# A change to a kernel

A Trainium2 kernel in Tile. Each change is traced through the code before it is run; then its result is given, and at the end why.

## The inputs

From the reference program:

~~~python
D_MODEL = 1024
BATCH = 1
SEQ = 1024
DEPTH = 2
GRID_W = 64
CTX_LEN = 256
HEAD_DIM = 64
GLA_HEADS = 4
NA_HEADS = 6
SWA_HEADS = 6
SWA_KV_HEADS = 2
GLA_W = GLA_HEADS * HEAD_DIM
NA_W = NA_HEADS * HEAD_DIM
SWA_W = SWA_HEADS * HEAD_DIM
SWA_KV_W = SWA_KV_HEADS * HEAD_DIM
MIX_WIDTH = GLA_W + NA_W + SWA_W
GLA_RANK = 16
GLA_TAU = 16.0
GLA_CHUNK = 64
NA_KH = 8
NA_KW = 16
NA_QW = 16
NA_CB = NA_KW + NA_QW
SWA_WINDOW = 128
SWA_BLOCK = 128
ROPE_THETA = 10000.0
NORM_EPS = 1e-6
D_FF = -(-8 * D_MODEL // (3 * 256)) * 256
IN_SPLITS = (GLA_W, GLA_W, GLA_W, GLA_W, GLA_RANK, GLA_RANK, NA_W, NA_W, NA_W, SWA_W, SWA_KV_W, SWA_KV_W)
IN_WIDTH = sum(IN_SPLITS)
kernel_name = 'hybrid_parallel_head_groups_dit'
_drawn_inputs = setup_inputs
def setup_inputs(seed: int = 0) -> dict:
    key = jax.random.key(seed)
    ks = jax.random.split(key, 24)
    f32 = jnp.float32
    D = D_MODEL
    def nrm(k, shape, s):
        return jax.random.normal(k, shape, f32) * s
    return {
        'x': nrm(ks[0], (BATCH, SEQ, D), 1.0),
        'c': nrm(ks[1], (BATCH, D), 1.0),
        'ctx': nrm(ks[2], (BATCH, CTX_LEN, D), 1.0),
        'c_ctx': nrm(ks[3], (D,), 1.0),
        'w_mod': nrm(ks[4], (DEPTH, D, 6 * D), 0.5 * D ** -0.5),
        'b_mod': nrm(ks[5], (DEPTH, 6 * D), 0.02),
        'norm_mix': 1.0 + nrm(ks[6], (DEPTH, D), 0.05),
        'norm_ffn': 1.0 + nrm(ks[7], (DEPTH, D), 0.05),
        'w_in': nrm(ks[8], (DEPTH, D, IN_WIDTH), D ** -0.5),
        'gla_wa2_f': nrm(ks[9], (DEPTH, GLA_RANK, GLA_W), GLA_RANK ** -0.5),
        'gla_ba_f': nrm(ks[10], (DEPTH, GLA_W), 0.5),
        'gla_wa2_b': nrm(ks[11], (DEPTH, GLA_RANK, GLA_W), GLA_RANK ** -0.5),
        'gla_ba_b': nrm(ks[12], (DEPTH, GLA_W), 0.5),
        'gla_norm': 1.0 + nrm(ks[13], (DEPTH, GLA_W), 0.05),
        'na_rpb': nrm(ks[14], (DEPTH, NA_HEADS, 2 * NA_KH - 1, 2 * NA_KW - 1), 0.1),
        'swa_sink': nrm(ks[15], (DEPTH, SWA_HEADS), 0.5),
        'w_out': nrm(ks[16], (DEPTH, MIX_WIDTH, D), MIX_WIDTH ** -0.5),
        'w_gate': nrm(ks[17], (DEPTH, D, D_FF), D ** -0.5),
        'w_up': nrm(ks[18], (DEPTH, D, D_FF), D ** -0.5),
        'w_down': nrm(ks[19], (DEPTH, D_FF, D), D_FF ** -0.5),
        'final_norm': 1.0 + nrm(ks[20], (D,), 0.05),
    }
def setup_inputs(seed=0):
    import zlib
    import numpy as np
    out = dict(_drawn_inputs(seed))
    spreads = {}
    factors = {'norm_mix': 3.772,
     'gla_wa2_f': 3.36,
     'gla_wa2_b': 3.295,
     'gla_norm': 7.884,
     'na_rpb': 8.0,
     'swa_sink': 8.0,
     'norm_ffn': 6.167}
    for name, (base, spread) in spreads.items():
        noise = np.random.default_rng([zlib.crc32(name.encode()), seed]).standard_normal(out[name].shape)
        drawn = base * np.exp(spread * noise) if base else spread * noise
        out[name] = jnp.asarray(drawn.astype(out[name].dtype))
    for name, factor in factors.items():
        out[name] = (out[name] * factor).astype(out[name].dtype)
    return out
~~~

## The kernel

This version passes the check below. Parts that the changes do not touch are left out, as marked.

~~~python
import math
from contextlib import ExitStack
import numpy as np
import concourse.bass as bass
import concourse.tile as tile
from concourse import mybir
from concourse.masks import make_identity
from concourse._compat import with_exitstack
F32 = mybir.dt.float32
F32R = mybir.dt.float32r
I32 = mybir.dt.int32
AF = mybir.ActivationFunctionType
ALU = mybir.AluOpType
AX = mybir.AxisListType
# ... lines 15 to 17 left out
KD = 8
T = 1024
C = 256
N = T + C
DEPTH = 2
# ... lines 23 to 26 left out
B0, B1, BC = (0, 512), (512, 512), (1024, 256)
KR = (4, 16)
RP_H, RP_W = 23, 63
def host_constants():
    f = np.float32
    t = np.arange(T)
    row = (t // 64).astype(f)
# ... lines 34 to 76 left out
def hybrid_layers(ctx: ExitStack, tc: tile.TileContext, A, K, out):
    nc = tc.nc
    V, S, G, PE, SY = nc.vector, nc.scalar, nc.gpsimd, nc.tensor, nc.sync
    cst = ctx.enter_context(tc.tile_pool(name="cst", bufs=1))
    big = ctx.enter_context(tc.tile_pool(name="big", bufs=1))
    wp = ctx.enter_context(tc.tile_pool(name="wp", bufs=1))
    wk = ctx.enter_context(tc.tile_pool(name="wk", bufs=1))
    sm = ctx.enter_context(tc.tile_pool(name="sm", bufs=8))
    ps = ctx.enter_context(tc.tile_pool(name="ps", bufs=1, space=PSUM))
    dr = ctx.enter_context(tc.tile_pool(name="dr", bufs=1, space=DRAM))
    uid = [0]
    def nm(s):
        uid[0] += 1
        return f"{s}_{uid[0]}"
# ... lines 91 to 94 left out
    def t_w2(s, shape=(128, 512), dt=F32):
        return wk.tile(list(shape), dt, tag="w2", name=nm(s), bufs=6)
    def t_ev(s):
        return wk.tile([128, 512], F32, tag="ev", name=nm(s), bufs=3)
    def t_rt(s):
        return wk.tile([128, 112], F32, tag="rt", name=nm(s), bufs=2)
    def t_p(s):
        return wk.tile([128, 640], F32, tag="p5", name=nm(s), bufs=4)
    def p_a(s):
        return ps.tile([128, 512], F32, tag="pa", name=nm(s), bufs=2)
    def p_b(s):
        return ps.tile([128, 512], F32, tag="pb", name=nm(s), bufs=3)
    def p_c(s):
        return ps.tile([128, 512], F32, tag="pc", name=nm(s), bufs=3)
# ... lines 109 to 120 left out
    rows = t_w2("rows", (128, 128))
# ... lines 122 to 132 left out
    pv = cst.tile([128, 64], F32, name="pv")
    bmT = cst.tile([128, 96], F32, name="bmT")
# ... lines 135 to 137 left out
    sT = cst.tile([128, KD, 32], F32, name="sT")
# ... lines 139 to 151 left out
    modT = [cst.tile([128, 2, 48], F32, name=f"modT{l}") for l in range(DEPTH)]
    av = [cst.tile([128, 2, 2, 8], F32, name=f"av{l}") for l in range(DEPTH)]
# ... lines 154 to 159 left out
    xD = [dr.tile([128, KD, N], F32, name=f"xD{l}") for l in range(DEPTH)]
# ... lines 161 to 171 left out
    def t_raw(name, shape, dt=F32):
        return wp.tile(shape, dt, tag="wr", name=nm(name), bufs=2)
    def run(gen):
        for _ in gen:
            pass
    def merge(a, b, na, nb, drain=True):
        live = [True, True]
        while live[0] or (drain and live[1]):
# ... lines 180 to 192 left out
        h = wp.tile(shape, F32R, tag="wx", name=nm(name + "h"), bufs=8)
        S.activation(h, raw, AF.Copy)
        l = wp.tile(shape, F32R, tag="wx", name=nm(name + "l"), bufs=8)
# ... lines 196 to 218 left out
    def mod_vectors(l, w):
        for v in range(2):
            V.scalar_tensor_tensor(av[l][:, w, v], modT[l][:, v, 24 * w + 8:24 * w + 16], 1.0,
                                   pv[:, 16 + 16 * w + 8 * l:24 + 16 * w + 8 * l], ALU.add, ALU.mult)
    def modulation_first(l):
        acc = p_a("mod")
# ... lines 225 to 236 left out
        tp = p_a("modt")
# ... lines 238 to 246 left out
    def modulation(l, u0, u1, alloc, bank):
        def fetch(i):
            u, q = u0 + i // 4, i % 4
            if u == u1:
                return None
            rv = alloc().rearrange("p (k f) -> p k f", k=2)
            G.dma_start(rv, A["w_mod"][l, 256 * q:256 * q + 256, 512 * u:512 * u + 512]
                        .rearrange("(k p) f -> p k f", p=128))
            return rv
        ahead = fetch(0)
        yield
        for u in range(u0, u1):
            mac = wk.tile([128, 128], F32, tag="mac", name=nm("mac"), bufs=1)
            for q in range(4):
                rv, ahead = ahead, fetch(4 * (u - u0) + q + 1)
                acc = bank("mod")
                for k in range(2):
                    for j in range(4):
                        PE.matmul(acc[32 * j:32 * j + 32, 0:128], sT[:, 2 * q + k, :], rv[:, k, 128 * j:128 * j + 128],
                                  start=(k == 0), stop=(k == 1), tile_position=(0, 32 * j))
                if q == 0:
                    V.tensor_copy(mac, acc[:, 0:128])
                else:
                    V.tensor_tensor(mac, mac, acc[:, 0:128], ALU.add)
                yield
            tp = bank("modt")
            PE.transpose(tp[:, 0:128], mac, ident)
            for v in range(2):
                V.tensor_tensor(modT[l][:, v, 4 * u:4 * u + 4],
                                tp[:, 0:128].rearrange("p (j r) -> p j r", r=32)[:, :, v],
                                bmT[:, 48 * l + 4 * u:48 * l + 4 * u + 4], ALU.add)
            if u == 3 or u == 9:
                mod_vectors(l, u // 6)
            yield
    def square_sums(x, blks):
        ss = {}
        def add(k, blk):
# ... lines 284 to 295 left out
    def token_rstd(ss, n):
# ... lines 297 to 299 left out
        rq = small("rq", 8)
# ... lines 301 to 328 left out
    def block_rstd(ss, blk):
        rq = token_rstd(ss[blk[0]], blk[1])
# ... lines 331 to 382 left out
    def gla(l, hh, hl, ctx_out, before, given):
# ... lines 384 to 417 left out
        for o, n in blks:
            tp = p_b("zt")
# ... lines 420 to 454 left out
        def chain():
            state = [[None, None], [None, None]]
            for d, blk, visit in ((0, BC, 0), (1, BC, 1), (0, B0, 0), (1, B1, 0), (0, B1, 1), (1, B0, 1)):
                for p in range(2):
                    state[p][d] = yield from gla_block(l, p, d, blk, visit, qT[p], kT[p], oT[p], vtile,
                                                       state[p][d], ctx_out or blk is not BC)
        def finish():
            fb = blks if ctx_out else blks[1:]
            pb = p_b("gms")
            for p in range(2):
                for o, n in fb:
                    sq = t_w2("osq")
                    S.activation(sq[:, :n], oT[p][:, o:o + n], AF.Square)
                    for j in range(n // 128):
                        c = 2 * (10 * p + o // 128 + j)
                        PE.matmul(pb[:, c:c + 2], sq[:, 128 * j:128 * j + 128], bones, start=True, stop=True)
# ... lines 471 to 473 left out
            for p in range(2):
                gn = pv[:, 56 + 2 * l + p:57 + 2 * l + p]
                for o, n in fb:
                    nt, c = n // 128, 2 * (10 * p + o // 128)
                    sg = t_w2("sg")
                    SY.dma_start(sg[:, :n], sgD[l][p][:, o:o + n])
                    bc = t_w2("bc")
                    V.tensor_copy(bc[:, :n].rearrange("p (j c) -> p j c", c=64),
                                  fq[:, c:c + 2 * nt].unsqueeze(2).to_broadcast([128, 2 * nt, 64]))
                    tp = p_c("fqt")
                    for j in range(nt):
                        PE.transpose(tp[:, 128 * j:128 * j + 128], bc[:, 128 * j:128 * j + 128], ident)
                    ov = oT[p][:, o:o + n]
                    V.scalar_tensor_tensor(ov, ov, gn, tp[:, :n], ALU.mult, ALU.mult)
                    G.tensor_tensor(ov, ov, sg[:, :n], ALU.mult)
# ... lines 489 to 491 left out
    def gla_block(l, p, d, blk, visit, qT, kT, oT, vtile, st_in, full):
        o, n = blk
        nt, nch = n // 128, n // 64
        la = t_w2("lac")
        SY.dma_start(la[:, :n], laD[l][2 * p + d][:, o:o + n])
        bp = p_b("bp")
        for j in range(nt):
            PE.matmul(bp[:, j * 128:(j + 1) * 128], la[:, j * 128:(j + 1) * 128], tri[:, d, :], start=True, stop=True)
# ... lines 500 to 503 left out
        if full:
            qi, ki = t_w2("qi"), t_w2("ki")
            S.activation(qi[:, :n], bp[:, :n], AF.Exp, scale=1.0 / 16)
            V.tensor_tensor(qi[:, :n], qi[:, :n], qT[:, o:o + n], ALU.mult)
            S.activation(ki[:, :n], bp[:, :n], AF.Exp, scale=-1.0 / 16)
            V.tensor_tensor(ki[:, :n], ki[:, :n], kT[:, o:o + n], ALU.mult)
        bl = small("bl", 8)
        V.tensor_copy(bl[:, :nch], bv[:, :, last])
        ke = t_w2("ke")
        V.tensor_tensor(ke[:, :n].rearrange("p (a b) -> p a b", b=64),
                        bl[:, :nch].unsqueeze(2).to_broadcast([128, nch, 64]), bv, ALU.subtract)
        S.activation(ke[:, :n], ke[:, :n], AF.Exp, scale=1.0 / 16)
        V.tensor_tensor(ke[:, :n], ke[:, :n], kT[:, o:o + n], ALU.mult)
        yield
        tp = p_b("ket")
        for j in range(nt):
            PE.transpose(tp[:, j * 128:(j + 1) * 128], ke[:, j * 128:(j + 1) * 128], ident)
        kx = t_w2("kx")
        V.tensor_copy(kx[:, :n], tp[:, :n])
# ... lines 523 to 525 left out
        for c in range(nch):
            r = 64 * (c % 2)
            t = o // 128 + c // 2
            for h in range(2):
                PE.matmul(csv(c)[64 * h:64 * h + 64],
# ... lines 531 to 534 left out
        sx = wk.tile([128, 7, 64], F32, tag="sx", name=nm("sx"), bufs=2)
        st_out = wk.tile([128, 64], F32, tag="gst", name=nm("gst"), bufs=6)
        enter, cur = {}, st_in
        for i, c in enumerate(order):
            nxt = st_out if i == nch - 1 else sx[:, i, :]
            enter[c] = cur
            if cur is None:
                V.tensor_copy(nxt, csv(c))
            else:
                V.scalar_tensor_tensor(nxt, cur, dec[:, c:c + 1], csv(c), ALU.mult, ALU.add)
# ... lines 545 to 548 left out
        at = [p_c("at"), p_c("at")]
        for c in range(nch):
            for h in range(2):
                cv = slice(c * 64, (c + 1) * 64)
                PE.matmul(at[h][64 * (c % 2):64 * (c % 2) + 64, (c // 2) * 64:(c // 2) * 64 + 64],
# ... lines 554 to 557 left out
        def onto(h, c0, n, lhsT, rhs, row):
            PE.matmul(op[64 * h:64 * h + 64, c0:c0 + n], lhsT, rhs, start=first[h], stop=True,
                      tile_position=(row, 64 * h), skip_group_check=True)
            first[h] = False
        for c in range(nch):
            if enter[c] is not None:
# ... lines 564 to 567 left out
        for t0 in range(0, nt, 2):
            am = t_w2("am")
            G.memset(am, 0.0)
            for h in range(2):
                for r in range(2):
                    V.copy_predicated(
                        am[64 * r:64 * r + 64].rearrange("p (j h b) -> p h j b", h=2, b=128)[:, h, :, 64 * r:64 * r + 64],
                        tri[64 * r:64 * r + 64, d, 64 * r:64 * r + 64].bitcast(I32).unsqueeze(1).to_broadcast([64, 2, 64]),
# ... lines 576 to 585 left out
        V.tensor_tensor(oT[:, o:o + n], op[:, :n], oT[:, o:o + n], ALU.add)
        return st_out
    def store_parts(dst, src, o, n, scale, grid=False):
        hi, lo = t_ev("hi"), t_ev("lo")
        hr, lr = hi.bitcast(F32R), lo.bitcast(F32R)
        if grid:
            S.activation(hr.rearrange("p (n r c) -> p r n c", r=8, c=16),
                         src.rearrange("p (r n c) -> p r n c", n=4, c=16), AF.Copy, scale=scale)
            for i in range(4):
                lv, hv = [t[:, 128 * i:128 * i + 128].rearrange("p (r c) -> p r c", c=16) for t in (lr, hi)]
                V.scalar_tensor_tensor(lv, src.rearrange("p (r c) -> p r c", c=64)[:, :, 16 * i:16 * i + 16], scale, hv,
                                       ALU.mult, ALU.subtract)
        else:
            S.activation(hr[:, :n], src[:, :n], AF.Copy, scale=scale)
            V.scalar_tensor_tensor(lr[:, :n], src[:, :n], scale, hi[:, :n], ALU.mult, ALU.subtract)
        SY.dma_start(dst[0][:, o:o + n], hi[:, :n])
        SY.dma_start(dst[1][:, o:o + n], lo[:, :n])
    def swa_proj(l, hh, hl, ctx_out):
        w_in = A["w_in"][l]
        for g in range(2):
            ws = wtok(w_in, ((2208 + 192 * g, 192), (2592 + 64 * g, 64), (2720 + 64 * g, 64)), (2, 3) if g == 0 else ())
            for o, n in (BC, B0, B1):
                sts = []
                for j in range(n // 128):
                    t = o // 128 + j
                    pt = p_a("swp")
# ... lines 612 to 615 left out
                    st = t_p("swst")
                    with tc.high_priority(600):
                        tm = t_ev("swtm")
                        S.activation(tm[:, 256:320], pt[:, 256:320], AF.Copy)
                        SY.dma_start(vswD[l][t * 128:(t + 1) * 128, 64 * g:64 * g + 64], tm[:, 256:320])
                        if o < 1024:
# ... lines 622 to 624 left out
                            V.tensor_tensor(st[:, 0:256].rearrange("p (h c) -> p h c", c=32),
                                            pt[:, 0:256].rearrange("p (h c) -> p h c", c=32),
                                            rt[:, 0:32].unsqueeze(1).to_broadcast([128, 8, 32]), ALU.mult)
                            V.tensor_tensor(m4, rev(pt, 32, [[64, 4], [-32, 2], [1, 32]]),
                                            rt[:, 32:96].rearrange("p (a c) -> p a c", a=2).unsqueeze(1)
                                            .to_broadcast([128, 4, 2, 32]), ALU.mult)
                            G.tensor_tensor(st[:, 0:256], st[:, 0:256], tm[:, 0:256], ALU.add)
# ... lines 632 to 635 left out
                    sts.append(st)
                    yield
                for i in range(1 if o == 1024 and not ctx_out else 0, 2):
                    tt = p_a("tab")
                    for j, st in enumerate(sts):
                        PE.transpose(tt[:, j * 128:(j + 1) * 128], st[:, 128 * i:128 * i + 128], ident)
                    with tc.high_priority(600):
                        store_parts(swD[l][2 * g + i], tt, o, n, qsc if i else -0.125)
    def nv_proj(l, hh, hl):
        w_in = A["w_in"][l]
        ws = wtok(w_in, ((1824, 384),), (3,))
        for t in range(10):
            pt = p_a("nvp")
            proj_tok(ws, hh, hl, t, pt, 0, 384)
            ev = t_ev("nvev")
# ... lines 651 to 654 left out
    def nqk_proj(l, hh, hl, ctx_out):
        w_in = A["w_in"][l]
        for p in range(3):
            for qk in range(2):
                w = wcols(w_in, 1056 + 384 * qk + 128 * p)
                for blk in (BC, B0, B1):
                    o, n = blk
                    if blk is BC and qk == 0 and not ctx_out:
                        continue
                    pt = p_a("nqk")
                    proj_T(w, hh, hl, blk, pt)
                    store_parts(naD[l][2 * p + qk], pt, o, n, 1.0 if qk else -0.125, qk == 0 and blk is not BC)
# ... lines 667 to 678 left out
    def qk(dst, q, k, qs, ks):
        PE.matmul(dst, qs(q), ks(k[0]), start=True, stop=False)
        line[:] = [PE.matmul(dst, qs(q), ks(k[1]), start=False, stop=True)]
    def softmax_pair(nl, emit_loc, emit_ctx, bias, nsk, m, sums):
        sc = p_c("sc")
        pr = [t_p("P") if nsk is not None else wp.tile([128, 640], F32, tag="wx", name=nm("P"), bufs=8)
              for _ in range(2)]
# ... lines 686 to 688 left out
        for i in range(2 if nl else 0):
            sl.append(p_c("sl"))
            emit_loc(i, sl[i][:, 0:nl])
        for i in range(2):
            V.tensor_scalar(pr[i][:, nl:nl + 256], sc[:, i * 256:(i + 1) * 256], 1.0,
                            BIG if nsk is None else nsk[:, i:i + 1], ALU.mult, ALU.min, accum_out=m[:, i:i + 1])
            if nl:
                V.tensor_tensor_reduce(out=pr[i][:, 0:nl], in0=sl[i][:, 0:nl], in1=bias(i), scale=1.0,
                                       scalar=m[:, i:i + 1], op0=ALU.add, op1=ALU.min, accum_out=m[:, i:i + 1])
        for i in range(2):
            P = pr[i][:, 0:nl + 256]
            exps[:] = [S.activation(P, P, AF.Exp, bias=m[:, i:i + 1], scale=-1.0, accum_out=sums[:, i:i + 1])]
        return pr
    exps, line = [], []
# ... lines 703 to 707 left out
    def turn_pair(pr, nck, banks):
        res = []
        for g, c in enumerate(range(0, nck, 2)):
            w = min(2, nck - c)
            tp = banks[g]("ptp")
            for cc in range(w):
                for i in range(2):
                    line[:] = [PE.transpose(tp[:, (cc * 2 + i) * 128:(cc * 2 + i + 1) * 128],
                                            pr[i][:, (c + cc) * 128:(c + cc + 1) * 128], ident)]
            pT = t_w2("pT")
            if c >= 2:
                S.activation(pT[:, :w * 256], tp[:, :w * 256], AF.Copy)
            else:
                V.tensor_copy(pT[:, :w * 256], tp[:, :w * 256])
            res.append(pT)
        return res
    def pv_pair(pT, nck, vfun, op):
        for c in range(nck):
            for i in range(2):
                o = ((c % 2) * 2 + i) * 128
                line[:] = [PE.matmul(op[64 * i:64 * i + 64], vfun(i, c), pT[c // 2][:, o:o + 128],
                                     start=(c == 0), stop=(c == nck - 1), tile_position=(0, 64 * i))]
    def denominators(mins, sums, nt, nsk=None, grid=False):
        bc = t_w2("bc")
        n = 128 * nt
        rr = small("rr", 8)
        if nsk is not None:
            e = small("e", 8)
            V.tensor_tensor(e[:, :2 * nt].rearrange("p (j h) -> p j h", h=2),
                            mins[:, :2 * nt].rearrange("p (j h) -> p j h", h=2),
                            nsk.unsqueeze(1).to_broadcast([128, nt, 2]), ALU.subtract)
            S.activation(e[:, :2 * nt], e[:, :2 * nt], AF.Exp)
            V.tensor_tensor(sums[:, :2 * nt], sums[:, :2 * nt], e[:, :2 * nt], ALU.add)
        V.reciprocal(rr[:, :2 * nt], sums[:, :2 * nt])
        V.tensor_copy(bc[:, :n].rearrange("p (j c) -> p j c", c=64),
                      rr[:, :2 * nt].unsqueeze(2).to_broadcast([128, 2 * nt, 64]))
        rt = p_b("rrt")
        for j in range(nt):
            PE.transpose(rt[:, 128 * j:128 * j + 128], bc[:, 128 * j:128 * j + 128], ident)
        ys = t_w2("ys")
# ... lines 748 to 753 left out
    def normalised(ys, op, nt, grid=False):
# ... lines 755 to 759 left out
        V.tensor_tensor(dst, dst, num, ALU.mult)
    def pipeline(tiles):
        late = []
        def step(scores=None):
            if scores is None or len(late) == 2:
                turns, values = late.pop(0)
# ... lines 766 to 771 left out
        for scores, turns, values in tiles:
            step(scores)
            late.append((turns, values))
            yield
        while late:
            step()
    def swa_mix(l, ctx_out):
# ... lines 779 to 782 left out
        def tile(pair, qs, nsk, b, i, jt, nt, box):
            lo, hi = (max(i - 1, 0), min(i + 2, 8)) if i < 8 else (0, 0)
            m0 = 128 * (lo - i + 1) if i < 8 else 0
            cks = list(range(lo, hi)) + [8, 9]
            nl = 128 * (hi - lo)
            def qsl(x):
                return x[:, i * 128:(i + 1) * 128]
            def scores():
                if jt == 0:
                    box["m"], box["sums"] = small("m", 8), small("sums", 8)
                box[jt] = softmax_pair(
                    nl,
                    lambda a, dst: qk(dst, qs[a], ks[pair[a][0]], qsl, lambda x: x[:, lo * 128:hi * 128]),
                    lambda a, dst: qk(dst, qs[a], ks[pair[a][0]], qsl, lambda x: x[:, T:N]),
                    lambda a: swam[:, m0:m0 + nl], nsk,
                    box["m"][:, 2 * jt:2 * jt + 2], box["sums"][:, 2 * jt:2 * jt + 2])
            def vf(a, c):
                o = cks[c] * 128 + 64 * pair[a][0]
                return vsw[:, o:o + 64]
            def turns():
                box[jt] = turn_pair(box[jt], len(cks), (p_b, p_b, p_b))
                if jt == nt - 1:
                    box["ys"] = denominators(box["m"], box["sums"], nt, nsk)
            def values():
                if jt == 0:
                    box["op"] = p_b("swo")
                op = box["op"]
                pv_pair(box[jt], len(cks), vf, op[:, 128 * jt:128 * jt + 128])
                if jt == nt - 1:
                    ys = box["ys"]
                    normalised(ys, op, nt)
                    for a in range(2):
                        r0 = 640 + 64 * (3 * pair[a][0] + pair[a][1])
                        G.dma_start(yD[l][b][r0:r0 + 64, :], ys[64 * a:64 * a + 64, :128 * nt])
            return scores, turns, values
        def tiles():
            for pair in (((0, 0), (0, 1)), ((1, 0), (1, 1)), ((0, 2), (1, 2))):
# ... lines 820 to 822 left out
                for b, grp in enumerate(((0, 1, 2, 3), (4, 5, 6, 7), (8, 9))[:3 if ctx_out else 2]):
                    box = {}
                    for jt, i in enumerate(grp):
# ... lines 826 to 830 left out
    def na_mix(l, ctx_out):
# ... lines 832 to 834 left out
        def tile(p, qs, ks, half, n, nt, gms, vw, box):
            ctx_tile = half == 2
            def qsl(x):
                o = T + 128 * n if ctx_tile else (4 * half + n) * 128
                return x[:, o:o + 128]
            def ksl(x):
                return x[:, 0:T].rearrange("p (r c) -> p r c", c=64)[:, 4 * half:4 * half + 12, CS[n]:CS[n] + 32]
            def scores():
                if n == 0:
                    box["m"], box["sums"] = small("m", 8), small("sums", 8)
                box[n] = softmax_pair(
                    0 if ctx_tile else 384,
                    lambda j, dst: qk(dst, qs[j], ks[j], qsl, ksl),
                    lambda j, dst: qk(dst, qs[j], ks[j], qsl, lambda x: x[:, T:N]),
                    lambda j: gms[j][:, PAT[n] * 384:(PAT[n] + 1) * 384],
                    None, box["m"][:, 2 * n:2 * n + 2], box["sums"][:, 2 * n:2 * n + 2])
            def vf(a, c):
                if c < 3 and not ctx_tile:
                    o = ((n % 2) * 4 + half + c) * 128 + 64 * a
                    return vw[n // 2][:, o:o + 64]
                o = (c if ctx_tile else c - 3) * 384 + 128 * p + 64 * a
                return vctx[:, o:o + 64]
            def turns():
                box[n] = turn_pair(box[n], 2 if ctx_tile else 5, (p_a, p_a, p_b))
                if n == nt - 1:
                    box["ys"] = denominators(box["m"], box["sums"], nt, grid=not ctx_tile)
            def values():
                if n == 0:
                    box["op"] = p_b("nao")
                op = box["op"]
                pv_pair(box[n], 2 if ctx_tile else 5, vf, op[:, n * 128:(n + 1) * 128])
                if n == nt - 1:
                    normalised(box["ys"], op, nt, grid=not ctx_tile)
                    G.dma_start(yD[l][half][256 + 128 * p:384 + 128 * p, :], box["ys"][:, :128 * nt])
            return scores, turns, values
        def tiles():
            for p in range(3):
# ... lines 872 to 884 left out
                for i in range(2):
                    gt = t_raw("gt", [128, 16, 48])
# ... lines 887 to 892 left out
                    gts.append(gt)
                for half in range(2):
                    gms = []
                    for i in range(2):
# ... lines 897 to 899 left out
                        for pi in range(3):
                            v = gm[:, pi * 384:(pi + 1) * 384].rearrange("p (a b) -> p a b", b=32)
                            G.tensor_tensor(v, v, rev(gts[i], (15 - a0) * 48 + 47 - PCOL[pi], [[-48, 12], [-1, 32]]),
                                            ALU.add)
                        gms.append(gm)
# ... lines 905 to 908 left out
    def out_proj(l, blks):
        yh, yl = [t_h("yh") for _ in range(KD)], [t_h("yl") for _ in range(KD)]
        x = [t_s("x") for _ in range(KD)]
        nn = N if len(blks) == 3 else T
        for k in range(KD):
            SY.dma_start(x[k][:, :nn], xD[l][:, k, :nn])
        ss, add = square_sums(x, blks)
        with tc.issue_after(exps[0].ins):
            S.preload_act_table(AF.Silu)
        def part(grp):
            for o, n in grp:
                for k in range(KD):
                    r = t_w2("yr")
# ... lines 922 to 924 left out
            for m in range(KD):
                w = wcols(A["w_out"][l], 128 * m)
                for o, n in grp:
                    pt = either(p_a, p_c, "op")
                    proj_T(w, yh, yl, (o, n), pt)
                    v = 1 if o == 1024 else 0
                    V.scalar_tensor_tensor(x[m][:, o:o + n], pt[:, :n], modT[l][:, v, 16 + m:17 + m],
                                           x[m][:, o:o + n], ALU.mult, ALU.add)
                    add(m, (o, n))
                    G.dma_start(xmD[m][:, o:o + n], x[m][:, o:o + n])
                yield
        run(part(blks[:-1]))
        def norms():
            for blk in blks[:-1]:
                rs = block_rstd(ss, blk)
                yield
                r = rs()
                for k in range(KD):
                    xv = x[k][:, blk[0]:blk[0] + blk[1]]
                    if blk == BC:
                        modulate(l, 1, xv, r[:, :C], k, yh, yl, blk, False)
                    else:
                        scaled(l, xv, r, k, yh, yl, blk)
                    yield
        run(merge(part(blks[-1:]), norms(), 1, 2))
        return x, yh, yl, block_rstd(ss, blks[-1])
    def scaled(l, xv, rs, k, hh, hl, blk):
        o, n = blk
        b = modT[l][:, 0, 24 + k:25 + k]
        V.scalar_tensor_tensor(xv, xv, av[l][:, 1, 0, k:k + 1], rs[:, :n], ALU.mult, ALU.mult)
        parts(xv, b, (hh[k][:, o:o + n], hl[k][:, o:o + n]))
    def parts(v, b, dst):
        S.activation(dst[0], v, AF.Identity, bias=b)
        V.scalar_tensor_tensor(dst[1], v, b, dst[0].bitcast(F32), ALU.add, ALU.subtract)
    def t_x(s, dt=F32R):
        return wp.tile([128, 2, 512], dt, tag="wx", name=nm(s), bufs=8)
# ... lines 961 to 963 left out
    def token_sums(l, x, yh, yl, rs, ops, ctx_too):
# ... lines 965 to 969 left out
        db = sm.tile([128, 4], F32, tag="db", name=nm("db"), bufs=1)
        V.tensor_tensor(db, modT[l][:, 0, 28:32], modT[l][:, 0, 24:28], ALU.subtract)
        r = rs()
        a = av[l][:, 1, 0]
        def scale(kk):
            xv = half(x[kk], 1)
            V.scalar_tensor_tensor(xv, xv, a[:, kk:kk + 1], r, ALU.mult, ALU.mult)
        def low(v, b, dst):
            V.scalar_tensor_tensor(dst[1], v, b, dst[0].bitcast(F32), ALU.add, ALU.subtract)
# ... lines 979 to 988 left out
        b2 = [modT[l][:, 0, 28 + k:29 + k] for k in range(4)]
        for k in range(4):
# ... lines 991 to 994 left out
            ops["t3"][k] = whole(t_s("t3", F32R) if k == 0 else t_x("t3"))
            parts(v12, db[:, k:k + 1], ops["t3"][k])
        yield
        for k in range(4):
            t1, v22, v21 = half(x[k], 0), half(x[k + 4], 1), half(x[k + 4], 0)
            V.tensor_tensor(t1, v22, t1, ALU.subtract)
            if ctx_too:
                V.tensor_tensor(v21, v21, t1, ALU.subtract)
                ops["t2"][k] = whole(t_s("t2", F32R) if k else t_x("t2"))
# ... lines 1004 to 1021 left out
    def gates_seven(l, x, yh, yl, rs, ctx_too):
# ... lines 1023 to 1029 left out
        def load(f, name, i):
            t = t_raw("wr", [128, KD, 128])
# ... lines 1032 to 1035 left out
        def made(v):
            t = t_x("ws")
# ... lines 1038 to 1040 left out
        def weights():
# ... lines 1042 to 1045 left out
            for j, (f, name) in enumerate(jobs):
# ... lines 1047 to 1051 left out
                s1, s2, s3 = t_w2("s1"), t_w2("s2"), t_w2("s3")
                G.tensor_tensor(s1, a21, a22, ALU.add)
# ... lines 1054 to 1063 left out
        feed = weights()
        ready = [next(feed) for _ in range(3)]
        def take():
            w = ready.pop(0)
            new = next(feed, None)
            if new is not None:
                ready.append(new)
            return [[t.rearrange("p (k f) -> p k f", f=128)[:, k] for t in w] for k in range(4)]
        def product(i, bank, start):
            w, b = take(), ops[order[i]]
            for k in range(4):
                for q, (p, m) in enumerate(((0, 0), (0, 1), (1, 0))):
                    pieces = b[k][m] if isinstance(b[k][m], list) else [b[k][m]]
                    n = 512 // len(pieces)
                    for c, v in enumerate(pieces):
                        PE.matmul(bank[:, n * c:n * c + n], w[k][p], v, start=(start and k == 0 and q == 0),
                                  stop=(k == 3 and q == 2), skip_group_check=not start)
            return w
        def context(w, half, bank):
            for k in range(4):
                for q, (p, y) in enumerate(((0, yh), (0, yl), (1, yh))):
                    PE.matmul(bank[:, 0:C], w[k][p], y[4 * half + k][:, T:N], start=(half == 0 and k == 0 and q == 0),
                              stop=(half == 1 and k == 3 and q == 2))
        def context_done(j, i, bank):
            f = jobs[j][0] + i
            if j % 2 == 0:
                c = wk.tile([128, 7, 64], F32, tag="sx", name=nm("gc"), bufs=2)
# ... lines 1091 to 1093 left out
            c = t_ev("uc")[:, 0:C]
            V.tensor_tensor(c, gates.pop((j - 1, "c", i)), bank[:, 0:C], ALU.mult)
            SY.dma_start(aD[f][:, T:N], c)
        gates = {}
        def result(j, i):
            c = t_ev("us") if j % 2 else t_p("gs")[:, 0:512]
            gates[j, i] = c
            return c
        def done(j, i):
# ... lines 1103 to 1106 left out
            G.tensor_tensor(c, c, gates.pop((j - 1, i)), ALU.mult)
            SY.dma_start(aD[f + i // 2][:, 512 * (i % 2):512 * (i % 2) + 512], c)
            gates.pop((j, i))
        def first_sum(j, pa, pb):
            p1 = t_w2("p1")
            S.activation(p1, pa, AF.Copy)
            V.tensor_tensor(result(j, 0), p1, pb, ALU.add)
# ... lines 1114 to 1124 left out
        sums = token_sums(l, x, yh, yl, rs, ops, ctx_too)
        held = {}
        for j in range(2):
            held[j] = first_products(j, p_a("q1"), p_b("q2"))
            first_sum(j, *held[j])
            if j == 0:
                next(sums)
        held[2] = first_products(2, p_c("q1"), p_b("q2"))
        next(sums)
        if early == 4:
            held[3] = first_products(3, p_b("q1"), p_b("q2"))
        run(sums)
        for j in range(len(jobs)):
            if j < early:
                pa, pb = held.pop(j)
            else:
                pa, pb = first_products(j, p_a("q1"), p_b("q2"))
# ... lines 1142 to 1145 left out
            p5 = t_w2("p5")
            S.activation(p5, pc, AF.Copy)
            product(3, pd, True)
            c22 = result(j, 3)
            S.activation(c22, pd, AF.Copy)
            product(4, pa, False)
            u2 = t_w2("u2")
            S.activation(u2, pa, AF.Copy)
            G.tensor_tensor(p5, p5, u2, ALU.add)
            G.tensor_tensor(c22, c22, p5, ALU.add)
            done(j, 3)
            product(5, pc, False)
            V.tensor_tensor(result(j, 1), u2, pc, ALU.add)
            done(j, 1)
            if ctx_too:
                bank = p_b("qc")
                context(take(), 0, bank)
            w = product(6, pd, False)
            if ctx_too:
                context(w, 1, bank)
# ... lines 1166 to 1207 stand in the diff
            for f0 in range(0, NF, KD):
                nf = min(KD, NF - f0)
                r = t_raw("wr", [128, KD, 128])
                SY.dma_start(r[:, 0:nf], A["w_down"][l][128 * f0:128 * (f0 + nf), 128 * m:128 * m + 128]
                             .rearrange("(k p) f -> p k f", p=128))
                w = split(r[:, 0:nf], "wd", [128, nf, 128])
                for f in range(f0, f0 + nf):
                    for q, (i, b) in enumerate(((0, 0), (0, 1), (1, 0))):
                        PE.matmul(pt[:, 0:n], w[i][:, f - f0, :], hs[f][b], start=(f == 0 and q == 0),
                                  stop=(f == NF - 1 and q == 2))
        def take(f, o, n, dst):
            r = t_w2("ar")[:, 0:n]
# ... lines 1220 to 1246 stand in the diff
            for f in range(NF):
                t = (t_h if f < 16 else t_s)("ha", F32R)
                hs.append(take(f, o, 512, [t[:, 0:512], t[:, 512:1024]]))
            xs = []
            for i in range(3):
# ... lines 1252 to 1258 stand in the diff
            if f % 2 == 0:
                t = t_x("hc").rearrange("p a b -> p (a b)") if f < 8 else t_s("hc", F32R)
            o = 512 * (f % 2)
            hs.append(take(f, T, C, [t[:, o:o + C], t[:, o + C:o + 2 * C]]))
        hh, hl = [t_h("hh") for _ in range(KD)], [t_h("hl") for _ in range(KD)]
        def norms():
            for rq, (o, n) in zip(rqs, (B0, B1)):
                rs = across(rq, n)
                for k in range(KD):
                    xv = t_w2("xn")
                    G.dma_start(xv, xD[l + 1][:, k, o:o + n])
                    modulate(l + 1, 0, xv, rs, k, hh, hl, (o, n), False)
                    if k % 2:
                        yield
        xs = []
# ... lines 1274 to 1290 stand in the diff
                t = (t_h if f < 16 else t_s)("ha", F32R)
                r = t_w2("ar")
                G.dma_start(r, aD[f][:, o:o + 512])
                hs.append([t[:, 0:512], t[:, 512:1024]])
                halve(hs[f], r)
        def sums(m, pts):
            for f0 in range(0, NF, KD):
                nf = min(KD, NF - f0)
                r = t_raw("wr", [128, KD, 128])
                SY.dma_start(r[:, 0:nf], A["w_down"][l][128 * f0:128 * (f0 + nf), 128 * m:128 * m + 128]
                             .rearrange("(k p) f -> p k f", p=128))
                w = split(r[:, 0:nf], "wd", [128, nf, 128])
                if len(pts) == 1:
                    product(pts[0], w, f0, nf)
                else:
                    kept.append((w, f0, nf))
        def product(span, w, f0, nf):
            pt, c0, n = span
            for f in range(f0, f0 + nf):
                for q, (i, b) in enumerate(((0, 0), (0, 1), (1, 0))):
                    PE.matmul(pt[:, 0:n], w[i][:, f - f0, :], hs[f][b][:, c0:c0 + n],
                              start=(f == 0 and q == 0), stop=(f == NF - 1 and q == 2))
        def rows(o):
            res = []
            for m in range(KD):
                if m >= 4:
                    xm = t_p("xm")[:, 0:512]
                elif m % 2 == 0:
                    t = t_s("xm")
                    xm = t[:, 0:512]
                else:
                    xm = t[:, 512:1024]
                SY.dma_start(xm, xmD[m][:, o:o + 512])
                res.append(xm)
            return res
        def add(x, m, span):
            pt, c0, n = span
            V.scalar_tensor_tensor(x[m][:, c0:c0 + n], pt[:, 0:n], modT[l][:, 0, 40 + m:41 + m],
                                   x[m][:, c0:c0 + n], ALU.mult, ALU.add)
        hs, kept = [], []
        hidden(0)
        x0 = rows(0)
        for m in range(KD):
            span = (either(p_a, p_b, "pd"), 0, 512)
            sums(m, [span])
            add(x0, m, span)
        hs.clear()
        hidden(512)
        spans = []
        for m in range(2):
            spans.append((p_a("pd"), 0, 512))
            sums(m, spans[m:])
            for j in range(2):
                final_block(x0, gain, (256 * m + 128 * j, 128))
        x1 = rows(512)
        for m in range(2):
            add(x1, m, spans[m])
        tops = []
        for m in range(2, KD - 1):
            span = (p_a("pd"), 0, 512)
            sums(m, [span])
            add(x1, m, span)
            if m == 4:
                tops = [final_top(x1, 128 * j, (p_c if j < 3 else p_b)("ft")) for j in range(4)]
        spans = [(p_a("pd"), 256 * i, 256) for i in range(2)]
        sums(KD - 1, spans)
        for i in range(2):
            for w in kept:
                product(spans[i], *w)
            add(x1, KD - 1, spans[i])
            for j in (2 * i, 2 * i + 1):
                final_rest(x1, gain, 128 * j, 512, tops[j], p_b("ft"))
    def final_half(x, t0, i, tp, sq):
        for k in range(4):
            PE.transpose(tp[:, k * 128:(k + 1) * 128], x[4 * i + k][:, t0:t0 + 128], ident)
        S.activation(t_ev("fj"), tp, AF.Square, accum_out=sq[:, i:i + 1])
    def final_top(x, t0, tp):
        sq = small("fs", 8)
        final_half(x, t0, 0, tp, sq)
        return tp, sq
    def final_rest(x, gain, t0, base, top, tp):
        tp, sq = [top[0], tp], top[1]
        final_half(x, t0, 1, tp[1], sq)
        fr = sq[:, 2:3]
        V.tensor_tensor(fr, sq[:, 0:1], sq[:, 1:2], ALU.add)
        inverse_root(fr, fr, 1.0 / D, 1)
        fo = wp.tile([128, D], F32, tag="wx", name=nm("fo"), bufs=8)
        for i in range(2):
            V.scalar_tensor_tensor(fo[:, 512 * i:512 * i + 512], tp[i], fr, gain[:, 512 * i:512 * i + 512],
                                   ALU.mult, ALU.mult)
        SY.dma_start(out[0, base + t0:base + t0 + 128, :], fo)
    def final_block(x, gain, blk, base=0):
        for t0 in range(blk[0], blk[0] + blk[1], 128):
            final_rest(x, gain, t0, base, final_top(x, t0, p_b("ft")), p_c("ft"))
    def first_load(blk):
# ... lines 1386 to 1389 left out
        for j in range(nt):
# ... lines 1391 to 1394 left out
            S.activation(t_w2("junk", (128, D), mybir.dt.bfloat16), r, AF.Square, accum_out=sq[:, j:j + 1])
            raws.append(r)
        inverse_root(sq[:, :nt], sq[:, :nt], 1.0 / D, nt)
        return raws, across(sq, n)
    def first_turn(blk, raws, k, dst):
        n = blk[1]
        tp = p_b("xt")
        for j in range(n // 128):
            PE.transpose(tp[:, j * 128:(j + 1) * 128], raws[j][:, k * 128:(k + 1) * 128], ident)
        S.activation(dst, tp[:, :n], AF.Copy)
        SY.dma_start(xD[0][:, k, blk[0]:blk[0] + n], dst)
        return tp[:, :n]
    ctx_raws, ctx_rs = first_load(BC)
    ctx_x = [t_s("xc") for _ in range(2)]
    def ctx_part(k):
        return ctx_x[k // 4][:, (k % 4) * C:(k % 4 + 1) * C]
    for k in range(KD):
        first_turn(BC, ctx_raws, k, ctx_part(k))
    modulation_first(0)
    for l in range(DEPTH):
        ctx_out = l < DEPTH - 1
        blks = (BC, B0, B1) if ctx_out else (B0, B1)
        if l == 0:
            hh, hl = [t_h("hh") for _ in range(KD)], [t_h("hl") for _ in range(KD)]
            def first_context():
                for k in range(KD):
                    modulate(0, 0, ctx_part(k), ctx_rs[:, :C], k, hh, hl, BC, k % 2 == 1)
            held = {}
            def first_fetch(blk):
                held[blk] = first_load(blk)
            def first_norm(blk):
                raws, rs = held[blk]
                for k in range(KD):
                    xt = first_turn(blk, raws, k, t_p("xe")[:, :blk[1]])
                    modulate(0, 0, xt, rs[:, :blk[1]], k, hh, hl, blk, False)
            given = [wcols(A["w_in"][0], c0, e) for c0, e in ((256, G), (0, G))]
            first_context()
            first_fetch(B0)
            before = {(B0[0], 0): [lambda: first_norm(B0)], (B0[0], 1): [lambda: first_fetch(B1)],
                      (B1[0], 0): [lambda: first_norm(B1)], (B1[0], 1): [load_constants, lambda: prep(0)]}
        else:
# ... lines 1436 to 1442 stand in the diff
        run(merge(seq(finish(), swa_mix(l, ctx_out)), proj, 1, 1))
        run(na_mix(l, ctx_out))
        x, hh, hl, rs = out_proj(l, blks)
        gates_seven(l, x, hh, hl, rs, ctx_out)
        if ctx_out:
            hh, hl, last_norm = down_next(l)
        else:
            gain = t_s("gain")[:, 0:D]
            SY.dma_start(gain, A["final_norm"].rearrange("(o d) -> o d", o=1).broadcast_to([128, D]))
            down_blocks(l, gain)
_INS = ['x', 'c', 'ctx', 'c_ctx', 'w_mod', 'b_mod', 'norm_mix', 'norm_ffn', 'w_in', 'gla_wa2_f', 'gla_ba_f',
        'gla_wa2_b', 'gla_ba_b', 'gla_norm', 'na_rpb', 'swa_sink', 'w_out', 'w_gate', 'w_up', 'w_down', 'final_norm']
_OUTS = [((1, 1024, 1024), 'float32')]
def kernel(**inputs):
    import numpy as _np
    import concourse.bacc as _bacc
    import concourse.tile as _tile
    from concourse import mybir as _mybir
    from concourse.bass_utils import run_bass_kernel_spmd as _run
# ... lines 1462 to 1472 left out
    for i, (shape, dtype) in enumerate(_OUTS):
        dt = _mybir.dt.from_np(_np.dtype(dtype))
        outs.append(nc.dram_tensor(f"out_{i}_dram", shape, dt, kind="ExternalOutput").ap())
# ... lines 1476 to 1480 left out
~~~

## The check

Each version is built for the chip and then run in the instruction-level simulator with its race detector on. The run must end, and the outputs must be finite and agree with the reference within bounds. A version can fail by a data race, a semaphore race, a deadlock, NaN or inf, wrong values, a read of memory that it has not written, or a refusal by the build. The simulator fills memory that was never written with NaN and refuses most reads of bytes that still belong to an earlier tile. Tile gives a tile its slot at its first write; tiles of one tag take their slots in the order in which the code first writes them, while other ready work may be reordered; a deadlock over slots is found when the kernel is built.

## Change 1, to the kernel above

~~~diff
--- before.py
+++ after.py
@@ -1166,42 +1166,55 @@
                 context_done(j, 1, bank)
             V.tensor_tensor(result(j, 2), u2, pd, ALU.add)
             done(j, 2)
-    def modulation_behind(l):
-        part = wk.tile([128, 7, 64], F32, tag="sx", name=nm("mpart"), bufs=2).rearrange("p a b -> p (a b)")[:, 0:384]
-        V.memset(part, 0.0)
-        pv4 = part.rearrange("p (v b) -> p v b", v=2)
-        for u in range(12):
-            acc = t_x("macc", F32)
-            nv = 2 if u < 4 else 1
-            for k in range(KD):
-                r = t_ev("wm")
+    def modulation_behind(l, u0, u1, row, sums, wide, ahead, every):
+        nu, nv = u1 - u0, 2 if u0 == 0 else 1
+        part = wk.tile([128, 128], F32, tag="mac", name=nm("mpart"), bufs=1)
+        pv4 = part[:, 0:16 * nu * nv].rearrange("p (v b) -> p v b", v=nv)
+        todo = [(u, k) for u in range(u0, u1) for k in range(KD)]
+        def rows():
+            for u, k in todo:
+                r = row("wm")[:, 0:512]
                 G.dma_start(r, A["w_mod"][l, 128 * k:128 * k + 128, 512 * u:512 * u + 512])
+                yield r
+        feed, ready, acc = rows(), [], None
+        for u, k in todo:
+            while len(ready) < ahead:
+                r = next(feed, None)
+                if r is None:
+                    break
+                ready.append(r)
+            r = ready.pop(0)
+            if k == 0:
+                acc = sums()
+            for v in range(nv):
+                if k == 0:
+                    V.tensor_scalar(acc[v], r, sT[:, k, v:v + 1], None, ALU.mult)
+                else:
+                    V.scalar_tensor_tensor(acc[v], r, sT[:, k, v:v + 1], acc[v], ALU.mult, ALU.add)
+            if k == KD - 1:
                 for v in range(nv):
-                    if k == 0:
-                        V.tensor_scalar(acc[:, v], r, sT[:, k, v:v + 1], None, ALU.mult)
-                    else:
-                        V.scalar_tensor_tensor(acc[:, v], r, sT[:, k, v:v + 1], acc[:, v], ALU.mult, ALU.add)
-                if k % 2:
-                    yield
-            for v in range(nv):
-                t = t_ev("mtr")
-                V.transpose(t, acc[:, v])
-                V.tensor_reduce(pv4[:, v, 16 * u:16 * u + 16], t.rearrange("p (b c) -> p b c", c=32),
-                                axis=AX.X, op=ALU.add)
-            yield
-        sel = t_ev("sel")
+                    t = wide("mtr")[:, 0:512]
+                    V.transpose(t, acc[v])
+                    V.tensor_reduce(pv4[:, v, 16 * (u - u0):16 * (u - u0) + 16],
+                                    t.rearrange("p (b c) -> p b c", c=32), axis=AX.X, op=ALU.add)
+            if k % every == every - 1:
+                yield
+        sel = wide("sel")[:, 0:512]
         V.memset(sel, 0.0)
         for g in range(4):
             r = slice(32 * g, 32 * g + 32)
             V.tensor_copy(rev(sel[r], 0, [[160, 4], [1, 32]]), ident[r, r].unsqueeze(1).to_broadcast([32, 4, 32]))
         tp = p_c("modt")
+        n = 4 * nu * nv
         for q in range(4):
-            PE.matmul(tp[:, 0:96], sel[:, 128 * q:128 * q + 128],
-                      part.rearrange("p (m q) -> p q m", q=4)[:, q], start=(q == 0), stop=(q == 3))
-        V.tensor_tensor(modT[l][:, :, 0:48], tp[:, 0:96].rearrange("p (v j) -> p v j", v=2),
-                        bmT[:, 48 * l:48 * l + 48].unsqueeze(1).to_broadcast([128, 2, 48]), ALU.add)
-        for w in range(2):
-            mod_vectors(l, w)
+            PE.matmul(tp[:, 0:n], sel[:, 128 * q:128 * q + 128],
+                      part[:, 0:4 * n].rearrange("p (m q) -> p q m", q=4)[:, q], start=(q == 0), stop=(q == 3))
+        V.tensor_tensor(modT[l][:, 0:nv, 4 * u0:4 * u1], tp[:, 0:n].rearrange("p (v j) -> p v j", v=nv),
+                        bmT[:, 48 * l + 4 * u0:48 * l + 4 * u1].unsqueeze(1).to_broadcast([128, nv, 4 * nu]), ALU.add)
+        w = 0 if u0 == 0 else 1
+        for v in range(nv):
+            V.scalar_tensor_tensor(av[l][:, w, v], modT[l][:, v, 24 * w + 8:24 * w + 16], 1.0,
+                                   pv[:, 16 + 16 * w + 8 * l:24 + 16 * w + 8 * l], ALU.add, ALU.mult)
         yield
     def down_next(l):
         def sums(m, hs, n, pt):
@@ -1220,27 +1233,32 @@
             G.dma_start(r, aD[f][:, o:o + n])
             halve(dst, r)
             return dst
-        def block(blk, hs, xs, aside):
+        def block(blk, hs, xs, aside, steps):
             o, n = blk
             v = 1 if blk == BC else 0
             ss = t_w2("ss")[:, 0:n]
             for m in range(KD):
                 SY.dma_start(xs[m], xmD[m][:, o:o + n])
+            for m in range(KD):
                 pt = either(p_a, p_b, "pd")
                 sums(m, hs, n, pt)
                 V.scalar_tensor_tensor(xs[m], pt[:, 0:n], modT[l][:, v, 40 + m:41 + m], xs[m], ALU.mult, ALU.add)
                 if blk != BC:
-                    SY.dma_start(xD[l + 1][:, m, o:o + n], xs[m])
+                    S.dma_start(xD[l + 1][:, m, o:o + n], xs[m])
                 if m == 0:
                     S.activation(ss, xs[m], AF.Square)
                 else:
                     sq = t_ev("sq")[:, 0:n]
                     S.activation(sq, xs[m], AF.Square)
                     V.tensor_tensor(ss, ss, sq, ALU.add)
-                for _ in range(4):
-                    next(aside, None)
+                if m in steps:
+                    for _ in range(steps[m]):
+                        next(aside, None)
             return token_rstd(ss, n)
-        aside = modulation_behind(l + 1)
+        def sums_of():
+            t = t_x("macc", F32)
+            return [t[:, 0], t[:, 1]]
+        aside = modulation_behind(l + 1, 0, 4, t_w2, sums_of, t_ev, 3, 2)
         rqs = []
         for o in (0, 512):
             hs = []
@@ -1252,7 +1270,7 @@
                 t = t_s("xm")
                 xs += [t[:, 0:512], t[:, 512:1024]]
             xs += [t_p("xm")[:, 0:512] for _ in range(2)]
-            rqs.append(block((o, 512), hs, xs, aside))
+            rqs.append(block((o, 512), hs, xs, aside, {m: 2 for m in range(1, 6)}))
         run(aside)
         hs, t = [], None
         for f in range(NF):
@@ -1274,17 +1292,12 @@
         for i in range(4):
             t = t_p("xm")
             xs += [t[:, 0:C], t[:, C:2 * C]]
-        rq = block(BC, hs, xs, norms_first(norms()))
+        rq = block(BC, hs, xs, norms(), {m: 1 for m in range(KD)})
         def last():
             rs = across(rq, C)
             for k in range(KD):
                 modulate(l + 1, 0, xs[k], rs[:, 0:C], k, hh, hl, BC, False)
         return hh, hl, last
-    def norms_first(gen):
-        for i, _ in enumerate(gen):
-            yield
-            yield
-            yield
     def down_blocks(l, gain):
         def hidden(o):
             for f in range(NF):
@@ -1436,7 +1449,10 @@
             given = ()
             before = {(BC[0], 0): [last_norm], (BC[0], 1): [lambda: prep(1)]}
         chain, finish = gla(l, hh, hl, ctx_out, before, given)
-        rest = modulation(l, 4, 12, lambda: t_raw("wm", [128, 1024]), p_a) if l == 0 else iter(())
+        if l == 0:
+            rest = modulation(l, 4, 12, lambda: t_raw("wm", [128, 1024]), p_a)
+        else:
+            rest = modulation_behind(l, 4, 12, t_p, lambda: [t_p("macc")[:, 0:512]], t_ev, 2, 4)
         proj = seq(swa_proj(l, hh, hl, ctx_out), nv_proj(l, hh, hl), nqk_proj(l, hh, hl, ctx_out))
         proj = merge(proj, rest, 2, 1)
         run(merge(chain(), proj, 1, 1, False))
~~~

### Trace

1. Hunks in order.
- `modulation_behind` takes `u0, u1, row, sums, wide, ahead, every`. `part` moves from tag "sx" to "mac" ([128,128], bufs 1). Rows come from `row`, accumulators from `sums()`, and the select product shrinks to `n = 4 * nu * nv` columns. `mod_vectors` is inlined.
- `block` in `down_next`: the eight `xmD` loads move ahead of the products, `xD` stores move to `S.dma_start`, and aside steps follow a dict.
- `down_next` now makes units 0 to 3 only: rows from `t_w2` (tag "w2", 6 slots), `ahead` 3, accumulator in "wx".
- `norms_first` is removed; `norms()` steps once per m.
- Layer 1 `rest` becomes `modulation_behind(l, 4, 12, t_p, lambda: [t_p("macc")[:, 0:512]], t_ev, 2, 4)`: rows and accumulator in tag "p5" (4 slots), merged with the projections.

2. Index sums of the new helper. First call: nu=4, nv=2, so `part` columns 0:128, n=32; targets are `modT[l][:, 0:2, 0:16]` and `bmT` 48:64, shape [128,2,16] on both sides. Second call: nu=8, nv=1, also 128 columns and n=32; targets are `modT[l][:, 0:1, 16:48]` and `bmT` 64:96. Each u writes 16 columns on all partitions, as 512/32=16, so `part` is fully written without the removed memset. The scale vector for w=0 reads columns 8:16, inside 0:16; for w=1 it reads 32:40, inside 16:48. These close.

3. Are context columns missing for u≥4? Only v=0 is made there. Layer 1 has `ctx_out` False, so `blks` is (B0, B1), and `out_proj` takes v=0 for both. The context norm needs w=0 for v=1, which the first call makes. Closed.

4. `part` in tag "mac" with one slot: in layer 0 `modulation` uses `mac` per u, and that generator is drained by the later merge before `down_next`. The first call ends at `run(aside)`, and the second begins in layer 1. No nested pair is open. Closed.

5. `block` aside steps: 5 values of m times 2 is 10 per block, 20 k per block at `every` 2. After the first block k index 19 is done, so u=2, k=3; two rows wait in "w2" and macc is open. The next block's `take` rows pass through other "w2" slots: 6 less 2 rows, the old `ss` having been read by `token_rstd`. The waiting rows' consumers write an already placed `acc`, so they can release. 32 k give 16 yields plus one; `run(aside)` takes any remainder. No cycle shows.

6. `norms()` yields at odd k: 4 per block, 8 in total. Steps `{m: 1 for m in range(KD)}` give 8 calls, and the eighth reaches the yield after k=7 of B1, so all modulations are written. The `S.dma_start` store is a plain SBUF to DRAM transfer from ACT; the Trainium skill's DMA page lists ACT as an HWDGE issuer, with the plain copy allowed. Closed.

7. Now tag "p5" in layer 1. `t_p` says `tag="p5", ... bufs=4`. `swa_proj` takes `st = t_p("swst")` for each j and keeps it: `sts.append(st)`, `yield`. The transposes stand after the j loop: `for j, st in enumerate(sts): PE.transpose(...)`. For B0, n=512 means four st tiles are open together, which already fills the tag. Does the new `rest` hold anything in it at that moment?

8. First trips, with `merge(proj, rest, 2, 1)` read as two proj steps to one rest step (its body is partly left out; the count is tried otherwise in step 11).
- proj 1, 2: BC, stA and stB.
- rest 1, k=0..3: row0, row1, macc0, row2, row3, row4. row0's reader writes macc0, the fifth tile, so macc0 waits for stA or stB. In layer 1 BC takes i=1 only; its single `tt` can run and release both. This trip passes, leaving macc0 and row4 open.
- proj 3, 4: st0, st1 of B0. The four slots are macc0, row4, st0, st1.
- rest 2, k=4..7: row4 is read into macc0 and frees its slot; row5, row6, row7 and row8 follow through that slot. At k=7 `V.transpose(t, acc[v])` reads macc0, which frees. row8 stays in `ready`, placed.
- proj 5: st2 takes macc0's slot. Full: st0, st1, st2, row8.
- proj 6: st3 needs a fifth slot.

9. Can row8 be freed? Its only reader is u=5, k=0: `V.tensor_scalar(acc[v], r, ...)` with `acc = sums()`, a new `t_p("macc")`. That tile's first write comes in the code after st3 and after row9, so under the tag order it cannot be placed before st3. row8 stays.

10. Can st0 be freed without st3? It is read in the i=0 and i=1 transposes, and those for st0 to st2 do not read st3. Reordering could in principle run both. The PSUM tag decides: `pt = p_a("swp")` and `tt = p_a("tab")` share "pa" with 2 slots. j=3's `pt` is placed before either `tt`, and is read by `V.tensor_tensor(st[:, 0:256]..., pt[:, 0:256]...)`, which writes st3; it stays held. The first `tt` takes the other slot and needs st3's transpose before `store_parts` finishes with it. The second `tt` (i=1) has no slot, so the i=1 transposes of st0, st1 and st2 cannot run. None of the three is freed. The cycle is st3 → st0's i=1 read → second `tt` → first `tt` or pt3 → st3.

11. Does it depend on the merge phase? If rest were mid-unit when st3 came, macc would be open: its last reader at k=7 needs rows first written after st3, and st0..st2 plus macc again make four. At a unit boundary it is the prefetched row, as above. Since `ahead` is 2, once started and before its last unit `rest` always holds one of these. Rest has 64/4=16 steps plus one. With one proj step to two rest steps instead, rest would still span B0's four steps. So any interleaving of this ratio meets it. `tc.high_priority(600)` raises priority but does not change the tag's first-write order.

12. Was the earlier code free of this? Layer 1's `rest` was `iter(())` and layer 0's rows use `t_raw` (tag "wr"), so the four st tiles had "p5" to themselves during these projections. That agrees with the passing version.

13. Remaining place: `sel` and `mtr` from `t_ev` (3 slots) are short-lived, each read by the next V or PE instruction. No further fault is needed.

14. Forecast: index, coverage and engine checks hold. The fault met first is the slot cycle on "p5" in layer 1, with "pa" closing the escape through the second `tt`. It follows from code order and slot counts, so the builder should find it as a deadlock while scheduling `swa_proj` block B0, before any simulation.

Verdict before the run: it deadlocks (chance of passing: 4 in 100).

### Result

The version deadlocked.

~~~text
DeadlockException: Deadlock detected!
Tile wt_3199_18568 (needed by I-18569, InstDMACopy from kernel.py::212) is waiting for a slot of tag 'wr' of pool 'wp' (bufs=2); all of that tag's slots are held by wt_3193_18552, wt_3196_18560.
Tile wth_3194_18556 (needed by I-18557, InstActivation from kernel.py::194) is waiting for a slot of tag 'wx' of pool 'wp' (bufs=8); all of that tag's slots are held by wth_3009_17607, wth_3012_17615, wth_3015_17623, wth_3018_17631, wtl_3010_17609, wtl_3013_17617, wtl_3016_17625, wtl_3019_17633.
Tile swst_3111_18098 (needed by I-18104, InstTensorTensor from kernel.py::625) is waiting for a slot of tag 'p5' of pool 'wk' (bufs=4); all of that tag's slots are held by swst_3070_17849, swst_3087_17925, swst_3105_18044, wm_3099_17978.
Tile tab_3135_18188 (needed by I-18189, InstMatmult from kernel.py::641) is waiting for a slot of tag 'pa' of pool 'ps' (bufs=2); all of that tag's slots are held by swp_3110_18073, tab_3132_18177.
Tile rt_3148_18297 (needed by I-18298, InstDMACopy from kernel.py::624) is waiting for a slot of tag 'rt' of pool 'wk' (bufs=2); all of that tag's slots are held by rt_3113_18102, rt_3141_18228.
If the tiles on a line above must be live at the same time, raise bufs= for their tag or give some of them another tag.
  line 1492, in kernel: with _tile.TileContext(nc, schedule_with_timeline_sim=True) as tc:
~~~

## Trying a fix

Steps 7 to 10 found it: `swst_3111` is st3, `swst_3070`, `swst_3087` and `swst_3105` are st0 to st2, `wm_3099` is row8. `tab_3135` waits behind `swp_3110` and `tab_3132`. The helper's `p_c("modt")` likewise borrows a tag of the merged chain, so it moves too.

~~~diff
--- before.py
+++ after.py
@@ -1205,5 +1205,5 @@
             r = slice(32 * g, 32 * g + 32)
             V.tensor_copy(rev(sel[r], 0, [[160, 4], [1, 32]]), ident[r, r].unsqueeze(1).to_broadcast([32, 4, 32]))
-        tp = p_c("modt")
+        tp = p_a("modt")
         n = 4 * nu * nv
         for q in range(4):
@@ -1453,5 +1453,9 @@
             rest = modulation(l, 4, 12, lambda: t_raw("wm", [128, 1024]), p_a)
         else:
-            rest = modulation_behind(l, 4, 12, t_p, lambda: [t_p("macc")[:, 0:512]], t_ev, 2, 4)
+            mrow = []
+            def raw_row(s):
+                mrow[:] = [t_raw(s, [128, 1024])]
+                return mrow[0]
+            rest = modulation_behind(l, 4, 12, raw_row, lambda: [mrow[0][:, 512:1024]], t_ev, 1, 4)
         proj = seq(swa_proj(l, hh, hl, ctx_out), nv_proj(l, hh, hl), nqk_proj(l, hh, hl, ctx_out))
         proj = merge(proj, rest, 2, 1)
~~~

Tag "p5" is left to the four st tiles. Each unit keeps its sum in the unused half of its first row tile, so with `ahead` 1 the helper holds at most one of the two "wr" slots at a yield, as layer 0's `modulation` does beside the same projections. No space is added, and "pa" is borrowed only within one step, also as in layer 0. The risk left is a hidden "ev" or "mac" user, or a second fault that the deadlock hid. Chance of passing: 86 in 100.

The patched version passed the check.

The run confirms that with rows and sum in "wr" the check passes; the patched version was not run on a chip. The patch cures the fault and keeps modulation beside the projections. It gives up the row fetched ahead: with `ahead` 1 none waits at a yield, where layer 0's `fetch` keeps one. The move to `p_a("modt")` also affects the call in `down_next`; no message named tag "pc", and no run tested the move alone.

## Why change 1 failed

What decides the case is that slots of one tag are taken in the order of first writes in the code, so the prefetched row, whose reader must first write a later "p5" tile, cannot leave. The rule comes from the section on the check. Before the change, layer 1's `rest` was `iter(())` and layer 0's rows stood in "wr", so the four `swst` tiles had "p5" to themselves.

On a chip. The build stops while the instructions are being ordered, so no program exists and nothing reaches a chip.

The trace in hindsight. The forecast was right. Steps 8 to 10 decided it, and the message settles the doubt whether a row is still held when the fourth `swst` comes.

Step 11 holds for the mid-unit case too. With `every` 4 the first stop of each unit follows k=3 with row4 also in `ready`, but row4's reader writes the `macc` already placed, so row4 can leave and `macc` is the one slot that stays held.

Steps 8 and 11 rested on a guess at `merge`, whose body is partly left out. The message fits the trip: `wm_3099` is numbered between `swst_3087` and `swst_3105`, and no `macc` is among the holders, so the row is one fetched ahead at a unit boundary. That it is row8 in particular still rests on the count of step 8. The patched version does not depend on that phase for "p5", since the modulation no longer takes a slot there.

To carry over. When a generator that is interleaved with other work is given tiles from that work's tag, count the tiles that the other work keeps open together and add what the generator holds across each yield, prefetched rows included. If the sum exceeds bufs, check whether a holder's release needs a tile first written later in the same tag, directly or through another tag that is full, as "pa" was here for st0 to st2.
